# A change to a kernel

A Trainium2 kernel in raw Bass. Each change is traced through the code before it is run; then its result is given, and at the end why.

## The inputs

From the reference program:

~~~python
D_MODEL = 1024
BATCH = 1
SEQ = 1024
DEPTH = 1
GRID_W = 64
CTX_LEN = 256
MLA_HEADS = 8
QK_NOPE = 64
QK_ROPE = 32
V_HEAD = 64
Q_LORA = 384
KV_LORA = 256
Q_BLOCK = 128
ROPE_THETA = 10000.0
MLA_SCALE = (QK_NOPE + QK_ROPE) ** -0.5
M_HEADS = 4
M_DQK = 64
M_DV = 128
CHUNK = 128
N_EXPERTS = 32
TOP_K = 4
D_FF = 1024
SWIGLU_LIMIT = 7.0
SWIGLU_ALPHA = 1.702
MOE_BLOCK = 128
EPS = 1e-6
MLA_WIDTH = MLA_HEADS * V_HEAD
MLSTM_WIDTH = M_HEADS * M_DV
MIX_WIDTH = MLA_WIDTH + MLSTM_WIDTH
IN_SPLITS = (Q_LORA, KV_LORA, QK_ROPE, M_HEADS * M_DQK, M_HEADS * M_DQK, MLSTM_WIDTH, MLSTM_WIDTH, 4 * M_HEADS)
IN_WIDTH = sum(IN_SPLITS)
kernel_name = "hybrid_mla_mlstm_moe_dit_block"
_drawn_inputs = setup_inputs
def setup_inputs(seed: int = 0) -> dict:
    key = jax.random.key(seed)
    ks = jax.random.split(key, 24)
    L, D = DEPTH, D_MODEL
    nrm = lambda k, shape, scale: jax.random.normal(k, shape, jnp.float32) * scale
    gain = lambda k, shape: 1.0 + nrm(k, shape, 0.05)
    b_gates = (nrm(ks[9], (L, 4, M_HEADS), 0.3) + jnp.array([0.0, 3.0, 0.0, 3.0], jnp.float32)[None, :, None]).reshape(L, 4 * M_HEADS)
    return {
        "x": nrm(ks[0], (BATCH, SEQ, D), 1.0),
        "c": nrm(ks[1], (BATCH, D), 1.0),
        "ctx": nrm(ks[2], (BATCH, CTX_LEN, D), 1.0),
        "c_ctx": nrm(ks[3], (D,), 1.0),
        "w_mod": nrm(ks[4], (L, D, 6 * D), D ** -0.5),
        "b_mod": nrm(ks[5], (L, 6 * D), 0.01),
        "norm1_g": gain(ks[6], (L, D)),
        "w_in": nrm(ks[7], (L, D, IN_WIDTH), D ** -0.5),
        "b_gates": b_gates,
        "q_norm_g": gain(ks[8], (L, Q_LORA)),
        "w_uq": nrm(ks[10], (L, Q_LORA, MLA_HEADS * (QK_NOPE + QK_ROPE)), Q_LORA ** -0.5),
        "kv_norm_g": gain(ks[11], (L, KV_LORA)),
        "w_ukv": nrm(ks[12], (L, KV_LORA, MLA_HEADS * (QK_NOPE + V_HEAD)), KV_LORA ** -0.5),
        "m_norm_g": gain(ks[13], (L, MLSTM_WIDTH)),
        "w_out": nrm(ks[14], (L, MIX_WIDTH, D), MIX_WIDTH ** -0.5),
        "norm2_g": gain(ks[15], (L, D)),
        "router_w": nrm(ks[16], (L, D, N_EXPERTS), D ** -0.5),
        "router_b": nrm(ks[17], (L, N_EXPERTS), 0.01),
        "w_gu": nrm(ks[18], (L, N_EXPERTS, D, 2 * D_FF), D ** -0.5),
        "b_gu": nrm(ks[19], (L, N_EXPERTS, 2 * D_FF), 0.01),
        "w_down": nrm(ks[20], (L, N_EXPERTS, D_FF, D), D_FF ** -0.5),
        "b_down": nrm(ks[21], (L, N_EXPERTS, D), 0.01),
        "final_norm_g": gain(ks[22], (D,)),
    }
def setup_inputs(seed=0):
    import zlib
    import numpy as np
    out = dict(_drawn_inputs(seed))
    spreads = {}
    factors = {'q_norm_g': 6.347, 'router_b': 3.201, 'b_gu': 8.0, 'b_down': 8.0}
    for name, (base, spread) in spreads.items():
        noise = np.random.default_rng([zlib.crc32(name.encode()), seed]).standard_normal(out[name].shape)
        drawn = base * np.exp(spread * noise) if base else spread * noise
        out[name] = __import__('jax').numpy.asarray(drawn.astype(out[name].dtype))
    for name, factor in factors.items():
        out[name] = (out[name] * factor).astype(out[name].dtype)
    return out
~~~

## The kernel

This version passes the check below. Parts that the changes do not touch are left out, as marked.

~~~python
from contextlib import contextmanager
import numpy as np
import concourse.bass as bass
from concourse import mybir
F32 = mybir.dt.float32
F32R = mybir.dt.float32r
BF16 = mybir.dt.bfloat16
I32 = mybir.dt.int32
U32 = mybir.dt.uint32
ALU = mybir.AluOpType
ACT = mybir.ActivationFunctionType
AX = mybir.AxisListType
P = 128
D = 1024
KD = D // P
SEQ = 1024
CTX = 256
TX = SEQ // P
TC = CTX // P
NT = TC + TX
KEYS = SEQ + CTX
EPS = 1e-6
QL, KVL, NOPE, ROPE, VH, HEADS = 384, 256, 64, 32, 64, 8
MH, MQK, MV = 4, 64, 128
# ... lines 25 to 39 left out
def semaphores(nc, phase):
    taken = []
    def sem(name):
        taken.append(nc.alloc_semaphore(f"{phase}_{name}"))
        return taken[-1]
    yield sem
    RELEASED.extend(taken)
class Chain:
    def __init__(self, eng, sem, start=0):
        self.eng, self.sem, self.start, self.n = eng, sem, start, 0
    def done(self, ins):
        ins.then_inc(self.sem, 1)
        self.n += 1
        self.eng.wait_ge(self.sem, self.start + self.n)
# ... lines 54 to 58 left out
    def run(self, offset, items):
        out = []
        for name, shape, dt in items:
            out.append(self.at(name, shape, dt, offset))
            size = int(np.prod(shape[1:])) * (2 if dt == BF16 else 4)
            offset += -(-size // 32) * 32
        return out, offset
def phase_modulation(nc, a, m, PS):
    WIDE = 2 * D
    with semaphores(nc, "modulation") as sem:
        s_rows, s_id = sem("c_rows_in"), sem("ident_ready")
        s_cd, s_ct, s_exp = sem("mod_chain_dve"), sem("c_cols_ready"), sem("exp_ready")
# ... lines 71 to 73 left out
        s_v, s_vt, s_ld = sem("vec_rows_in"), sem("vec_rows_transposed"), sem("loads_done")
        wch = [m.at(f"wmod{k}", [P, WIDE], F32, SB0 + 4608 + 8192 * k) for k in range(KD)]
        (crow, ccol, cexp, vrows, mrows), _ = m.run(m.R1, [
            ("crow", [16, P], F32), ("ccol", [P, 16], F32), ("cexp", [P, 16], F32), ("vrows", [N_COLS, P], F32),
            ("mrows", [P, 512], F32)])
# ... lines 79 to 83 left out
        (m.x0, m.x1), _ = m.run(m.R1 + 32768 + 4 * KEYS + 8192, [("x0", [P, D], F32), ("x1", [P, D], F32)])
        with nc.Block() as block:
            @block.sync
            def _(sp):
                sp.dma_start(crow[0:KD, :], a["c"].rearrange("a (k p) -> (a k) p", p=P)).then_inc(s_rows, 16)
                sp.dma_start(crow[KD:2 * KD, :], a["c_ctx"].rearrange("(k p) -> k p", p=P)).then_inc(s_rows, 16)
                for k in range(KD):
                    sp.dma_start(wch[k][:, :], wsrc[k][:, 0:WIDE]).then_inc(s_w[k], 16)
                for t in range(TC):
                    sp.dma_start((m.x0, m.x1)[t][:, :], csrc[t]).then_inc(m.s_x[t], 16)
                for k in range(KD):
                    sp.dma_start(m.wA[:, k, 0:1024], w_in_src[k][:, C_MQ:C_O]).then_inc(m.s_wA[k], 16)
                sp.dma_start(m.wA[:, :, 1024:1040], a["w_in"].rearrange("l (k p) n -> p (l k) n", p=P)[:, :, C_G:]).then_inc(m.s_wA[KD], 16)
                sp.wait_ge(s_ld, 16 * 3)
            @block.gpsimd
            def _(pool):
                pool.memset(m.csilu[:, :, :], 0.0)
                pool.memset(m.ident[:, :], 0.0).then_inc(s_id, 1)
                pool.wait_ge(s_id, 1)
                pool.affine_select(out=m.ident[:, :], in_=m.ident[:, :], compare_op=ALU.not_equal, fill=1.0,
                                   base=0, pattern=[[-1, P]], channel_multiplier=1).then_inc(s_id, 1)
            @block.vector
            def _(dve):
# ... lines 107 to 123 left out
                for x in range(2):
                    cols = m.cols[:, 16 * x:16 * x + 16].rearrange("p (g q) -> p g q", g=4)
# ... lines 126 to 130 left out
            def _(pe):
                pe.wait_ge(s_id, 2)
                pe.wait_ge(s_rows, 32)
                pe.transpose(PS[:, 2, 0:16], crow[:, :], m.ident[0:16, 0:16]).then_inc(s_ct, 1)
                pe.wait_ge(s_v, 6 * 16)
                pe.transpose(PS[:, 3, 0:N_COLS], vrows[:, :], m.ident[0:N_COLS, 0:N_COLS]).then_inc(s_vt, 1)
                pe.wait_ge(s_silu, 1)
                for k in range(KD):
                    pe.wait_ge(s_w[k], 16)
                    for g in range(4):
                        mm = pe.matmul(PS[32 * g:32 * g + 32, 0, :], m.csilu[:, k, :], wch[k][:, 512 * g:512 * g + 512],
                                       start=(k == 0), stop=(k == KD - 1))
                mm.then_inc(s_mm, 1)
                pe.wait_ge(s_kept, 1)
                for q in range(4):
                    tr = pe.transpose(PS[:, 1, q * P:(q + 1) * P], mrows[:, q * P:(q + 1) * P], m.ident[:, :])
                tr.then_inc(s_t, 1)
            @block.scalar
            def _(act):
                bsrc = a["b_mod"][:, 0:WIDE].rearrange("l (r p) -> (l r) p", p=P)
                for x in range(2):
                    act.dma_start(vrows[16 * x:16 * x + 16, :], bsrc).then_inc(s_v, 16)
                for name, r in (("norm1_g", R_N1), ("q_norm_g", R_QN), ("kv_norm_g", R_KVN), ("m_norm_g", R_MN)):
                    src = a[name].rearrange("l (r p) -> (l r) p", p=P)
                    act.dma_start(vrows[r:r + src.shape[0], :], src).then_inc(s_v, 16)
                act.dma_start(m.bgates[:, :], a["b_gates"].to_broadcast([P, 16])).then_inc(s_ld, 16)
                act.dma_start(m.cs_tab[:, :, :], a["cs_tab"].rearrange("(t p) n -> p t n", p=P)).then_inc(s_ld, 16)
                act.dma_start(m.sn_tab[:, :, :], a["sn_tab"].rearrange("(t p) n -> p t n", p=P)).then_inc(s_ld, 16)
                act.wait_ge(s_col, 1)
                act.activation(cexp[:, :], PS[:, 2, 0:16], ACT.Exp, scale=-1.0).then_inc(s_exp, 1)
def phase_projection(nc, a, m, PS):
# ... lines 162 to 164 left out
    with semaphores(nc, "projection") as sem:
        s_ca, s_cd = sem("proj_chain_act"), sem("proj_chain_dve")
# ... lines 167 to 174 left out
        s_q, s_lat, s_o = sem("cq_done"), sem("ckv_done"), sem("o_gate_done")
# ... lines 176 to 185 left out
        (wm,), end = m.run(o_lat, [("later_wmod", [P, KD, 512], F32)])
        assert end <= m.W
        (xn, bm), end = m.run(SB0 + 4608, [("xn", [P, D], F32), ("later_bmod", [P, TX, P], F32)])
# ... lines 189 to 191 left out
        (junk, st, mraw, mrow0, mrow1), end = m.run(after_hx + 8192, [
            ("junk", [P, D], BF16), ("stats", [P, 16], F32), ("later_raw", [P, P], F32),
            ("later_row0", [P, P], F32), ("later_row1", [P, P], F32)])
        assert end <= 229344
        mrow, xt = (mrow0, mrow1), (m.x0, m.x1)
        (cqn, ckvn, krn, krt, selp, kw0, kw1), end = m.run(after_hx, [
            ("cqn", [P, QL], F32), ("ckvn", [P, KVL], F32), ("krn", [P, ROPE], F32), ("krt", [P, ROPE], F32),
            ("selp", [ROWS, 4, P], F32), ("kw0", [P, MH, MQK], F32), ("kw1", [P, MH, MQK], F32)])
        assert end <= after_hx + 8192
        (gg, gab, gln, ra, rwi, rem, rm, rws, mprev, rdec, m.qcol, m.dcol), end = m.run(m.wA_at, [
            ("gates", [P, NT, P], F32), ("gab", [P, NT, 8], F32), ("gln", [P, NT, 8], F32),
            ("ra", [ROWS, KEYS], F32), ("rwi", [ROWS, KEYS], F32), ("rem", [ROWS, KEYS], F32),
            ("rm", [ROWS, KEYS], F32), ("rws", [ROWS, KEYS], F32), ("mprev", [ROWS, NT + 1], F32), ("rdec", [ROWS, NT], F32),
            ("qcol", [P, 4, NT, 8], F32), ("dcol", [P, 4, NT], F32)])
        assert end <= m.R1
        ri, rf, rb = ra, rwi, rem
        (m.mkT,), end = m.run(m.R1, [("mkT", [P, 2, SEQ], F32)])
# ... lines 209 to 215 left out
        (cst0, cst1), end = m.run(m.R1 + 5 * 4096, [("cst0", [P, 2, MV + 1], F32), ("cst1", [P, 2, MV + 1], F32)])
# ... lines 217 to 236 left out
        with nc.Block() as block:
            @block.gpsimd
            def _(pool):
# ... lines 240 to 265 left out
            def _(sp):
# ... lines 267 to 291 left out
                for d in range(2):
                    dst = a["rowm"][:, d, :].rearrange("t (h n) -> h t n", n=P)
                    sp.dma_start(dst, rm[32 * d:32 * d + MH, :].rearrange("h (t n) -> h t n", n=P)).then_inc(s_rows, 16)
                    for e in range(2):
                        dst = a["roww"][:, d, e, :].rearrange("t (c n) -> c t n", n=P)
# ... lines 297 to 301 left out
            def _(act):
                chain = Chain(act, s_ca)
                def rstd(ssq, out, n, signal):
                    chain.done(act.activation(st[:, 3:4], ssq, ACT.Ln, bias=m.eps[:, 0:1], scale=1.0 / n))
                    act.activation(out, st[:, 3:4], ACT.Exp, scale=-0.5).then_inc(signal, 1)
# ... lines 307 to 312 left out
                def hx_copy(t):
                    act.wait_ge(s_xT, t + 1)
                    sc, sh = (m.s1c, R_CSH1) if t < TC else (m.s1x, R_SH1)
                    for k in range(KD // 2):
                        ins = act.activation(hx[t][:, k, :], T[:, k * P:(k + 1) * P], ACT.Identity,
                                             scale=sc[:, k:k + 1], bias=m.cols[:, sh + k:sh + k + 1])
# ... lines 319 to 338 left out
                for t in range(NT):
# ... lines 340 to 361 left out
                    if x:
                        act.wait_ge(s_cT, t + 1)
                        for k in range(QK_):
                            ins = act.activation(m.cqT[:, k, (t - TC) * P:(t - TC + 1) * P], T[:, k * P:(k + 1) * P], ACT.Copy,
                                                 scale=m.cols[:, R_QN + k:R_QN + k + 1])
                        act.activation(m.mkT[:, 0, (t - TC) * P:(t - TC + 1) * P], T[:, QL:QL + P], ACT.Copy).then_inc(s_cTa, 1)
            @block.vector
            def _(dve):
# ... lines 370 to 429 left out
                def gate_rows():
                    dve.wait_ge(s_gT, 1)
                    rows = PS[:, G0:G0 + 3, :].rearrange("p b n -> p (b n)")
# ... lines 433 to 464 left out
                def columns(pair):
                    dve.wait_ge(s_qc, pair + 1)
                    src = PS[:, G0:G0 + 3, :].rearrange("p b (x d r) -> p (b x) d r", d=2, r=32)
# ... lines 468 to 532 left out
            def _(pe):
# ... lines 534 to 574 left out
                rows = PS[:, G0:G0 + 3, :].rearrange("p b n -> p (b n)")
# ... lines 576 to 650 left out
def phase_mlstm(nc, a, m, PS):
# ... lines 652 to 654 left out
    with semaphores(nc, "mlstm") as sem:
        s_cd = sem("mlstm_chain_dve")
# ... lines 657 to 659 left out
        (m.hsum,), end = m.run(m.W, [("hsum", [P, TX, MH * MV], F32)])
        (ptt0, ptt1, ewt0, ewt1, qw0, qw1, other, small), end = m.run(end, [
            ("ptt0", [P, MH, P], F32), ("ptt1", [P, MH, P], F32), ("ewt0", [P, MH, P], F32), ("ewt1", [P, MH, P], F32),
            ("qw0", [P, 2, P], F32), ("qw1", [P, 2, P], F32), ("other", [P, MH * MV], F32), ("small", [P, 3, MH], F32)])
# ... lines 664 to 673 left out
        with nc.Block() as block:
            @block.sync
            def _(sp):
                for x, i, d in STEPS[4:]:
                    sp.wait_ge(s_e, x - 4)
                    sp.wait_ge(s_qw, x - 4)
                    m.spread(sp, x)
            @block.gpsimd
            def _(pool):
                for x, i, d in STEPS:
                    t, b, step = m.ORDER[d][i], x % 4, 1 - 2 * d
                    pool.wait_ge(m.s_bc[b], 48 * ((x - 1) // 4 + 1))
                    pool.affine_select(out=m.rowm[b][:, :, :], in_=m.rowm[b][:, :, :], compare_op=ALU.is_ge, fill=1e30,
                                       base=0, pattern=[[0, MH], [step, P]], channel_multiplier=-step).then_inc(s_msk, 1)
                    if x > 2:
                        pool.wait_ge(s_num, x - 2)
                    pool.tensor_tensor(qw[d][:, :, :], m.mqT[:, :, (t - TC) * P:(t - TC + 1) * P], m.roww[b][:, :, :], ALU.mult).then_inc(s_qw, 1)
                    if x > 2:
                        pool.wait_ge(s_u, x - 2)
                    w = m.qcol[:, QWS, t, 4 * d:4 * d + 4].rearrange("p (h o) -> p h o", o=1)
                    pool.tensor_tensor(kw[d][:, :, :], m.mk[:, t, :].rearrange("p (h n) -> p h n", h=MH),
                                       w.to_broadcast([P, MH, MQK]), ALU.mult).then_inc(s_kw, 1)
            @block.scalar
            def _(act):
                for x, i, d in STEPS:
                    t, b = m.ORDER[d][i], x % 4
                    act.wait_ge(s_msk, x)
                    if x > 2:
                        act.wait_ge(s_pt, x - 2)
                    for h in range(MH):
                        ins = act.activation(ewt[d][:, h, :], m.rowm[b][:, h, :], ACT.Exp, scale=-1.0,
                                             bias=m.qcol[:, QA, t, 4 * d + h:4 * d + h + 1])
                    ins.then_inc(s_e, 1)
            @block.vector
            def _(dve):
# ... lines 709 to 716 left out
                for x, i, d in STEPS:
# ... lines 718 to 728 left out
                    dst = m.hsum[:, t - TC, :] if first else other[:, :]
# ... lines 730 to 740 left out
            def _(pe):
                def scores(x, i, d):
# ... lines 743 to 745 left out
                    cols = slice((t - TC) * P, (t - TC + 1) * P)
                    for h in range(MH):
                        e, k = h % 2, h // 2
                        rows = slice(MQK * e, MQK * e + MQK)
# ... lines 750 to 753 left out
                for x, i, d in STEPS:
# ... lines 755 to 766 left out
                    for h in range(MH):
                        e, k = h % 2, h // 2
                        rows = slice(MQK * e, MQK * e + MQK)
# ... lines 770 to 777 left out
def phase_attention(nc, a, m, PS):
    DQ = NOPE + ROPE
    NQ = SEQ // P
# ... lines 781 to 786 left out
    with semaphores(nc, "attention") as sem:
# ... lines 788 to 792 left out
        s_kh, s_kl, s_v = sem("k_hi_kept"), sem("k_lo_kept"), sem("v_kept")
# ... lines 794 to 796 left out
        s_st, s_ex, s_pv, s_rc, s_o = sem("key_scores_done"), sem("exps_ready"), sem("pv_done"), sem("sum_inverted"), sem("attention_written")
        (m.w_out,), m.after_w_out = m.run(SB0 + 4608 + 4 * TX * MH * MV, [("w_out", [P, KD, D], F32)])
        base = m.W + 4 * TX * MH * MV
        items, end = m.run(base, [
# ... lines 801 to 808 left out
        (kTh0, kTh1, kTl0), end = m.run(m.R1, [
            ("kTh0", [DQ + 1, KEYS], F32R), ("kTh1", [DQ + 1, KEYS], F32R), ("kTl0", [DQ + 1, KEYS], F32R)])
# ... lines 811 to 814 left out
        (v0, v1), _ = m.run(m.after_w_out, [("v0", [P, NT, VH + 1], F32), ("v1", [P, NT, VH + 1], F32)])
# ... lines 816 to 820 left out
        outs = PS[:, O0, 0:NQ // 2 * (VH + 1)].rearrange("p (t n) -> p t n", n=VH + 1)
# ... lines 822 to 829 left out
        with nc.Block() as block:
            @block.sync
            def _(sp):
                def load(h, j):
                    sp.dma_start(wqh[j][:, :, 0:DQ], uq[:, :, h, :]).then_inc(s_w[j], 16)
                    sp.dma_start(wkh[j][:, :, :], ukv[:, :, h, 0:NOPE]).then_inc(s_w[j], 16)
                load(0, 0)
                for k in range(KVL // P):
                    sp.dma_start(wv[:, k, :, :], ukv[:, k, :, NOPE:]).then_inc(s_wv, 16)
                load(1, 1)
                sp.dma_start(m.w_out[:, :, :], a["w_out"].rearrange("l (k p) n -> p (l k) n", p=P)).then_inc(s_wo, 16)
                with sp.Fori(1, HEADS // 2) as i:
                    for j in range(2):
                        sp.wait_ge(s_qp, 2 * i + j - 1)
                        sp.wait_ge(s_kp, 2 * i + j - 1)
                        load(2 * i + j, j)
                sp.wait_ge(s_wo, 16)
            @block.scalar
            def _(act):
# ... lines 849 to 862 left out
                def mixer_rstd(h):
# ... lines 864 to 866 left out
                    act.activation(msv[:, 1, :], msln[:, :], ACT.Exp, scale=-0.5).then_inc(s_gr, 1)
                def exps(h, lo, hi):
                    for n in range(lo, hi):
                        act.wait_ge(s_st, h * NST + (n + 1))
                        act.activation(probT[:, n % NT, :], PS[:, T0 + n % 3, :], ACT.Exp).then_inc(s_ex, 1)
                def v_copies(lo, hi):
                    for t in range(lo, hi):
                        act.wait_ge(s_vp, t + 1)
                        act.activation(vall[:, t, :, 0:VH], PS[:, T0 + t % 3, :].rearrange("p (h n) -> p h n", h=HEADS), ACT.Copy).then_inc(s_v, 1)
# ... lines 876 to 883 left out
                act.wait_ge(s_v, NT)
# ... lines 885 to 904 left out
            def _(dve):
# ... lines 906 to 912 left out
                def q_rope(h):
                    dve.wait_ge(s_qp, h + 1)
                    for c in range(2):
                        cols = slice(512 * c, 512 * c + 512)
                        dve.tensor_scalar(qraw[0:NOPE, cols], PS[0:NOPE, S0 + c, :], SCALE, None, ALU.mult)
                        dve.tensor_tensor(qraw[NOPE:DQ, cols], PS[NOPE:DQ, S0 + c, :], cst[NOPE:DQ, cols], ALU.mult)
                        dve.tensor_tensor(rtmp[NOPE:DQ, :], PS[96:128, S0 + c, :], cst[96:128, cols], ALU.mult).then_inc(s_qc, 1)
# ... lines 920 to 923 left out
                    dve.sem_inc(s_qr, 1)
# ... lines 925 to 936 left out
                def output(h, half):
                    dve.wait_ge(s_pv, 2 * h + (half + 1))
                    dve.reciprocal(rinv[:, half, :].unsqueeze(2), outs[:, :, VH:VH + 1]).then_inc(s_rc, 1)
                    dve.wait_ge(s_rc, 2 * h + (half + 1))
                    t = half * NQ // 2
                    dve.tensor_tensor(m.attn[:, t:t + NQ // 2, bass.ds(h * VH, VH)], outs[:, :, 0:VH],
                                      rinv[:, half, :].unsqueeze(2).to_broadcast([P, NQ // 2, VH]), ALU.mult).then_inc(s_o, 1)
                def row_tile(tile, t):
                    return tile[:, bass.ds(t, 1), :].rearrange("p t n -> p (t n)")
                def mixer_square(h):
                    c, x, o = Chain(dve, s_gc, 10 * h), row_tile(m.hsum, h), row_tile(m.og, h)
                    dve.tensor_tensor(rtmp[:, :], x, x, ALU.mult).then_inc(s_gc, 1)
                    dve.tensor_scalar(o, o, 1.0, None, ALU.add).then_inc(s_gc, 1)
# ... lines 950 to 952 left out
                    dve.tensor_scalar(msv[:, 0, :], msv[:, 2, :], 1.0 / MV, EPS, ALU.mult, ALU.add).then_inc(s_gv, 1)
# ... lines 954 to 965 left out
                dve.sem_inc(s_o, 1)
# ... lines 967 to 1009 left out
            def _(pe):
# ... lines 1011 to 1026 left out
                def project_v(t):
                    if t >= 3:
                        pe.wait_ge(s_v, t - 2)
# ... lines 1030 to 1061 left out
                def weigh(h, j, half, t):
                    if t == 0:
                        pe.wait_ge(s_o, 2 * h + (half + 1))
# ... lines 1065 to 1086 left out
                pe.wait_ge(s_v, NT)
# ... lines 1088 to 1110 left out
def phase_output(nc, a, m, PS):
    with semaphores(nc, "output") as sem:
# ... lines 1113 to 1115 left out
        s_cd = sem("out_chain_dve")
# ... lines 1117 to 1122 left out
        s_z, s_ln = sem("zero_rows_set"), sem("x2_log_ready")
        items, end = m.run(m.after_w_out, [
# ... lines 1125 to 1129 left out
        items, end = m.run(m.W + 8 * TX * MH * MV, [
# ... lines 1131 to 1136 left out
        BC, KEPT = 768, 198176
        (bias_f, bhi), end = m.run(end, [("bias_f", [96, 2 * FF + D], F32), ("bhi", [96, BC], BF16)])
        assert end <= KEPT, end
        (m.bias3, m.logits, m.rbbc), end = m.run(KEPT, [
            ("bias3", [96, 2 * FF + D], BF16), ("logits", [P, TX, NE], F32), ("rbbc", [P, NE], F32)])
        assert end <= 205472, end
        xsrc = a["x"].rearrange("b (t p) d -> (b t) p d", p=P)
        acc = a["acc"].rearrange("(t p) d -> t p d", p=P)
        h2d = a["h2"].rearrange("(t p) d -> t p d", p=P)
        with nc.Block() as block:
            @block.sync
            def _(sp):
                sp.dma_start(xt[0][:, :], xsrc[0]).then_inc(s_x[0], 16)
                for dst, row in ((g1bc, M_G1), (s2bc, M_SC2), (sh2bc, M_SH2)):
                    sp.dma_start(dst[:, :], a["mod"][0:1, row:row + D].to_broadcast([P, D])).then_inc(s_bc, 16)
                sp.dma_start(n2bc[:, :], a["norm2_g"].to_broadcast([P, D])).then_inc(s_bc, 16)
                sp.dma_start(m.rbbc[:, :], a["router_b"].to_broadcast([P, NE])).then_inc(s_bc, 16)
# ... lines 1154 to 1159 left out
                sp.dma_start(acc[TX], junk[:, :]).then_inc(s_pad, 16)
                sp.dma_start(h2d[TX], junk[:, :]).then_inc(s_pad, 16)
                for t in range(TX):
# ... lines 1163 to 1166 left out
                    sp.dma_start(acc[t], x2[j][:, :]).then_inc(s_sx[j], 16)
# ... lines 1168 to 1173 left out
            def _(pool):
                c = Chain(pool, s_bp)
                pool.wait_ge(s_bi, 96)
                for lo in range(0, 2 * FF + D, BC):
                    cols = slice(lo, lo + BC)
                    c.done(pool.tensor_copy(bhi[:, :], bias_f[:, cols]))
                    c.done(pool.tensor_copy(m.bias3[0:32, cols], bhi[0:32, :]))
                    c.done(pool.tensor_tensor(bias_f[:, cols], bias_f[:, cols], bhi[:, :], ALU.subtract))
                    c.done(pool.tensor_copy(bhi[:, :], bias_f[:, cols]))
                    c.done(pool.tensor_copy(m.bias3[32:64, cols], bhi[32:64, :]))
                    c.done(pool.tensor_tensor(bias_f[:, cols], bias_f[:, cols], bhi[:, :], ALU.subtract))
                    c.done(pool.tensor_copy(m.bias3[64:96, cols], bias_f[64:96, cols]))
            @block.scalar
            def _(act):
                act.preload_act_table_set("natural_log_exp_and_others")
                def keep(t, j):
                    act.wait_ge(s_tc, t + 1)
                    act.activation(catT[j][:, 0:4, :], PS[:, 6, :].rearrange("p (k n) -> p k n", k=4), ACT.Copy).then_inc(s_tca, 1)
                def h2t(t):
                    act.wait_ge(s_th, t + 1)
                    act.activation(h2T[:, 0:4, :], PS[:, 4, :].rearrange("p (k n) -> p k n", k=4), ACT.Copy).then_inc(s_tha, 1)
                keep(0, 0)
                act.wait_ge(s_pad, 32)
                for t in range(TX):
                    j = t % 2
                    if t > 0:
                        h2t(t - 1)
                    if t + 1 < TX:
                        keep(t + 1, 1 - j)
                    act.wait_ge(s_x2, t + 1)
                    act.activation(junk[:, :], x2[j][:, :], ACT.Square, accum_out=xst[:, 0:1]).then_inc(s_ssq, 1)
                    act.wait_ge(s_xv, t + 1)
                    act.activation(xst[:, 3:4], xst[:, 1:2], ACT.Ln).then_inc(s_ln, 1)
                    act.wait_ge(s_ln, t + 1)
                    act.activation(xst[:, 2:3], xst[:, 3:4], ACT.Exp, scale=-0.5).then_inc(s_xr, 1)
                h2t(TX - 1)
            @block.vector
            def _(dve):
                dve.memset(junk[:, :], 0.0).then_inc(s_z, 1)
                c = Chain(dve, s_cd)
                def newton(v, r, tmp):
# ... lines 1215 to 1226 left out
                def logits(t):
                    dve.wait_ge(s_lg, t + 1)
                    dve.tensor_tensor(m.logits[:, t, :], PS[:, 4, 0:NE], m.rbbc[:, :], ALU.add).then_inc(s_lgd, 1)
                def residual(t, j):
# ... lines 1231 to 1237 left out
                    dve.tensor_tensor(x2[j][:, :], x2[j][:, :], xt[j][:, :], ALU.add).then_inc(s_x2, 1)
                    dve.wait_ge(s_ssq, t + 1)
                    dve.tensor_scalar(xst[:, 1:2], xst[:, 0:1], 1.0 / D, EPS, ALU.mult, ALU.add).then_inc(s_xv, 1)
# ... lines 1241 to 1243 left out
                    dve.tensor_tensor(h2[j][:, :], h2[j][:, :], sh2bc[:, :], ALU.add).then_inc(s_h2, 1)
# ... lines 1245 to 1259 left out
            def _(pe):
# ... lines 1261 to 1302 left out
NW = 12
NBLK = 64
GRID_W = 256
def expert_weights(a, m):
    w, end = m.run(SB0 + 4608, [(f"w{c}", [P, 2048], F32) for c in range(NW)])
# ... lines 1308 to 1310 left out
    def load(sp, e, c, signal):
        if c < 8:
            for g in range(2):
                src = gu_src[e, c // 4][:, 2 * (c % 4):2 * (c % 4) + 2, g, :]
                sp.dma_start(wv[c][:, :, g, :], src).then_inc(signal, 16)
        else:
            src = dn_src[e][:, 2 * (c - 8):2 * (c - 8) + 2, :]
            sp.dma_start(w[c].rearrange("p (k n) -> p k n", k=2), src).then_inc(signal, 16)
    return w, end, load
def phase_route(nc, a, m, PS):
    TK = TX * TOPK
    with semaphores(nc, "route") as sem:
        s_grid, s_cd, s_w0 = sem("index_constants_in"), sem("route_chain_dve"), sem("first_expert_in")
# ... lines 1324 to 1327 left out
        items, end = m.run(after_w, [
# ... lines 1329 to 1345 left out
        with nc.Block() as block:
            @block.sync
            def _(sp):
                sp.dma_start(grid[:, :], a["grid"]).then_inc(s_grid, 16)
                for c in range(NW):
                    m.load_weights(sp, 0, c, s_w0)
                sp.wait_ge(s_grid, 16)
                sp.wait_ge(s_w0, 8 * 32 + 4 * 16)
            @block.scalar
            def _(act):
                act.wait_ge(s_top, 1)
                act.activation(gt[:, :, :], gt[:, :, :], ACT.Exp).then_inc(s_exp, 1)
            @block.tensor
            def _(pe):
                pe.wait_ge(s_mask, 1)
                pe.matmul(PS[:, 0, 0:TX * NE], upper[:, :], mask[:, :, :], start=True, stop=True)
                pe.matmul(PS[:, 1, 0:TX * NE], ones[:, :], mask[:, :, :], start=True, stop=True).then_inc(s_cum, 1)
                pe.wait_ge(s_pair, 1)
                for j in range(TK):
                    mm = pe.matmul(PS[:, 2, 0:2 * NBLK], rowsel[:, j, :], pairs[:, j, :, :], start=(j == 0), stop=(j == TK - 1))
                mm.then_inc(s_tab, 1)
            @block.vector
            def _(dve):
# ... lines 1369 to 1384 left out
                dve.tensor_reduce(mask[:, :, :], oh.rearrange("p (t k) e -> p t e k", k=TOPK), AX.X, ALU.add).then_inc(s_mask, 1)
# ... lines 1386 to 1424 left out
                dve.sem_inc(s_pair, 1)
# ... lines 1426 to 1429 left out
                chain.done(dve.tensor_scalar(used[:, :], b0[:, :], float(NW), float(-NW), ALU.mult, ALU.add))
# ... lines 1431 to 1438 left out
                chain.done(dve.scalar_tensor_tensor(out=tokf[:, :], in0=empty[:, :], scalar=pad1, in1=PS[:, 2, 0:NBLK],
                                                    op0=ALU.mult, op1=ALU.add))
                chain.done(dve.tensor_scalar(m.tokens[:, :], tokf[:, :], -1.0, None, ALU.add))
def phase_experts(nc, a, m, PS):
    H = FF // 2
    SLOTS = 4
# ... lines 1445 to 1449 left out
    with semaphores(nc, "experts") as sem:
        s_w = [sem(f"weights_in{c}") for c in range(NW)]
        s_hi, s_lo, s_used, s_gb = sem("chunk_hi_ready"), sem("chunk_lo_ready"), sem("chunks_used"), sem("g2_rows_in")
        s_xg, s_sc = sem("rows_gathered"), sem("rows_added")
        s_step, s_yf, s_pc, s_cd = sem("indirect_dma_may_start"), sem("y_free"), sem("index_copied"), sem("expert_chain_dve")
        s_sel, s_g, s_sg = sem("selector_ready"), sem("gate_clamped"), sem("silu_ready")
# ... lines 1456 to 1458 left out
        items, end = m.run(SB0 + 4608 + NW * 8192, [(f"wh{c}", [P, 2048], F32R) for c in range(SLOTS)] + [(f"wl{c}", [P, 2048], F32R) for c in range(SLOTS)]
                           + [("xTh", [P, KD, P], F32R), ("xTl", [P, KD, P], F32R), ("hTh", [P, FF // P, P], F32R),
                              ("idxg", [P, 1], I32), ("idxs", [P, 1], I32), ("gcol", [P, 1], F32), ("sel", [96, P], BF16)])
        wh, wl = items[:SLOTS], items[SLOTS:2 * SLOTS]
        xTh, xTl, hTh, idxg, idxs, gcol, sel = items[2 * SLOTS:]
        assert end <= 198176
        (hTl, xg, hid, gc, sgm, g2bc), end = m.run(m.free, [
# ... lines 1466 to 1471 stand in the diff
        T_E, T_B, T_N = 0, NBLK, NBLK + NE
        def count(eng):
            return eng.value_load(m.table[0:1, T_N:T_N + 1], min_val=NE, max_val=NBLK - 1)
        def expert(eng, i):
            return eng.value_load(m.table[0:1, bass.ds(i, 1)], min_val=0, max_val=NE - 1)
        def bank4(half):
            return PS[:, TR + half, :].rearrange("p (q n) -> p q n", q=4)
        with nc.Block() as block:
            @block.sync
            def _(sp):
                sp.dma_start(g2bc[:, :], a["mod"][0:1, M_G2:M_G2 + D].to_broadcast([P, D])).then_inc(s_gb, 16)
                for c in range(NW):
                    sp.sem_inc(s_w[c], 32 if c < 8 else 16)
                with sp.Fori(1, NE) as e:
                    used = sp.value_load(m.table[0:1, bass.ds(e + T_B, 1)], min_val=0, max_val=NW * (NBLK - 2))
                    for c in range(NW):
# ... lines 1488 to 1493 stand in the diff
                def gather():
                    pool.indirect_dma_start(out=xg[:, :], out_offset=None, in_=a["h2"],
                                            in_offset=bass.IndirectOffsetOnAxis(ap=idxg[:, 0:1], axis=0)).then_inc(s_xg, 16)
                pool.sem_inc(s_yf, 1)
                pool.tensor_copy(idxg[:, :], m.tokens[:, 0:1]).then_inc(s_pc, 1)
                pool.wait_ge(s_pc, 1)
                gather()
                with pool.Fori(0, n) as i:
                    pool.wait_ge(s_tp, 4 * i + 2)
                    pool.tensor_copy(idxg[:, :], m.tokens[:, bass.ds(i + 1, 1)]).then_inc(s_pc, 1)
                    pool.tensor_copy(idxs[:, :], m.tokens[:, bass.ds(i, 1)]).then_inc(s_pc, 1)
                    pool.wait_ge(s_pc, 2 * i + 3)
                    pool.sem_inc(s_step, 1)
                    gather()
                    pool.wait_ge(s_y, i + 2)
                    pool.sem_inc(s_step, 1)
                    pool.indirect_dma_start(out=a["acc"], out_offset=bass.IndirectOffsetOnAxis(ap=idxs[:, 0:1], axis=0),
                                            in_=y[:, :], in_offset=None, compute_op=ALU.add).then_inc(s_sc, 16)
# ... lines 1512 to 1517 stand in the diff
                def transposes(src, half):
                    for q in range(4):
                        k = 4 * half + q
                        ins = pe.transpose(PS[:, TR + half, q * P:(q + 1) * P], src[:, k * P:(k + 1) * P], m.ident[:, :])
                    ins.then_inc(s_tp, 1)
# ... lines 1523 to 1531 left out
                with pe.Fori(0, n) as i:
# ... lines 1533 to 1535 left out
                    def step(c, kk):
                        if kk == 0:
                            pe.wait_ge(s_lo, i * NW + (c + 1))
                        if c < 8:
                            mm = product(G0 + 2 * (c // 4), xT, 2 * (c % 4) + kk, c % SLOTS, kk, c % 4 == 3 and kk == 1)
                        else:
                            mm = product(DN, hT, 2 * (c - 8) + kk, c % SLOTS, kk, c == NW - 1 and kk == 1)
# ... lines 1543 to 1590 left out
            def _(act):
                n = count(act)
                act.preload_act_table_set("silu_and_others")
                def keep(dst, half, which, scale=1.0):
                    act.wait_ge(s_tp, which)
                    act.activation(dst[0][:, 4 * half:4 * half + 4, :], bank4(half), ACT.Copy, scale=scale).then_inc(s_eh, 1)
                def split(c, e, used):
# ... lines 1598 to 1601 left out
                    act.activation(wh[c % SLOTS][:, :], w[c][:, :], ACT.Copy).then_inc(s_hi, 1)
                keep(xT, 0, 1)
                keep(xT, 1, 2)
                for c in range(SLOTS):
                    split(c, 0, None)
                with act.Fori(0, n) as i:
                    e = expert(act, i)
                    e1 = expert(act, i + 1)
                    def this(*cs):
                        for c in cs:
                            split(c, e, i * NW + (c + 1 - SLOTS))
                    def following(c):
                        split(c, e1, i * NW + (c + 1 + NW - SLOTS))
                    def silu(j):
                        act.wait_ge(s_g, 2 * i + (j + 1))
# ... lines 1617 to 1626 left out
                    silu(1)
                    this(11)
                    keep(hT, 1, 4 * i + 4, 1.0 / ALPHA)
                    following(0)
                    keep(xT, 0, 4 * i + 5)
                    following(1)
# ... lines 1633 to 1638 stand in the diff
                def keep(dst, half, which, scale=1.0):
                    dve.wait_ge(s_eh, which)
                    dve.scalar_tensor_tensor(out=dst[1][:, 4 * half:4 * half + 4, :], in0=bank4(half), scalar=scale,
                                             in1=dst[0][:, 4 * half:4 * half + 4, :].bitcast(F32), op0=ALU.mult,
                                             op1=ALU.subtract).then_inc(s_el, 1)
                def split(c, done):
                    dve.wait_ge(s_hi, done)
                    dve.tensor_tensor(wl[c % SLOTS][:, :], w[c % NW][:, :], wh[c % SLOTS][:, :].bitcast(F32), ALU.subtract).then_inc(s_lo, 1)
                dve.sem_inc(s_y, 1)
                dve.tensor_copy(sel[:, :], m.esel[:, 0:1].to_broadcast([96, P])).then_inc(s_sel, 1)
                keep(xT, 0, 1)
                keep(xT, 1, 2)
                for c in range(SLOTS):
                    split(c, c + 1)
                dve.wait_ge(s_gb, 16)
                with dve.Fori(0, n) as i:
                    chain = Chain(dve, s_cd, 3 * i)
                    def this(*cs):
                        for c in cs:
                            split(c, i * NW + (c + 1))
                    def hidden(j):
                        dve.wait_ge(s_used, i * NW + (4 * j + 4))
                        dve.tensor_scalar(gc[:, :], PS[:, G0 + 2 * j, :], 7.0, ALPHA, ALU.min, ALU.mult).then_inc(s_g, 1)
# ... lines 1662 to 1666 left out
                        dve.scalar_tensor_tensor(out=hj, in0=hj, scalar=1.0, in1=sgm[:, :], op0=ALU.add, op1=ALU.mult).then_inc(s_h, 1)
# ... lines 1668 to 1677 left out
                    dve.tensor_copy(sel[:, :], m.esel[:, bass.ds(i + 1, 1)].to_broadcast([96, P])).then_inc(s_sel, 1)
# ... lines 1679 to 1682 left out
                    this(12)
                    keep(xT, 0, 4 * i + 5)
                    this(13)
                    keep(xT, 1, 4 * i + 6)
                    dve.wait_ge(s_used, i * NW + NW)
                    dve.scalar_tensor_tensor(out=y.rearrange("p (g n) -> p g n", g=2), in0=PS[:, DN:DN + 2, :], scalar=gcol[:, :],
# ... lines 1689 to 1750 stand in the diff
def build_program(nc, a, last=9):
    m = Memory(nc)
    RELEASED.clear()
    a["mod"] = nc.dram_tensor("mod_dram", (1, 6 * D), F32).ap()
    a["acc"] = nc.dram_tensor("acc_dram", (SEQ + P, D), F32).ap()
    a["rowm"] = nc.dram_tensor("rowm_dram", (NT, 2, MH * P), F32).ap()
    a["roww"] = nc.dram_tensor("roww_dram", (NT, 2, 2, 2 * P), F32).ap()
    a["h2"] = nc.dram_tensor("h2_dram", (SEQ + P, D), F32).ap()
    (m.ident, m.cols, m.s1x, m.s1c, m.csilu, m.eps, m.bgates, m.cs_tab, m.sn_tab), end = m.run(SB0, [
        ("ident", [P, P], F32), ("cols", [P, N_COLS], F32), ("s1x", [P, KD], F32), ("s1c", [P, KD], F32),
        ("csilu", [P, KD, 32], F32), ("eps", [P, 1], F32), ("bgates", [P, 16], F32),
        ("cs_tab", [P, NT, ROPE], F32), ("sn_tab", [P, NT, ROPE], F32)])
    assert end <= SB0 + 4608
    (m.og, m.vaug, m.mk, m.mqT, m.cqT, m.ckvT, m.g16), end = m.run(SB0 + 4608, [
        ("og", [P, TX, MH * MV], F32), ("vaug", [P, NT, MH, MV + 1], F32), ("mk", [P, NT, MH * MQK], F32),
        ("mqT", [P, 2, SEQ], F32), ("cqT", [P, QL // P, SEQ], F32), ("ckvT", [P, KVL // P, KEYS], F32),
        ("g16", [P, NT, 4 * MH], F32)])
    m.W = end
    (m.wB,), m.wA_at = m.run(end, [("w_latents", [P, KD, C_MQ + MH * MV], F32)])
    (m.wA,), m.R1 = m.run(m.wA_at, [("w_mixer", [P, KD, C_O - C_MQ + 16], F32)])
    m.kT0 = m.at("kT0", [NOPE + ROPE, KEYS], F32, m.R1 + 32768)
    with nc.psum_tensor("PS", [P, 8, 512], F32) as PS:
        for n, phase in enumerate(PHASES):
# ... lines 1774 to 1780 stand in the diff
    pairs = ROPE // 4
    inv = (np.float32(10000.0) ** (-np.arange(pairs, dtype=np.float32) / np.float32(pairs))).astype(np.float32)
    ang = np.concatenate([row[:, None] * inv, col[:, None] * inv], axis=-1)
    cos, sin = np.cos(ang).astype(np.float32), np.sin(ang).astype(np.float32)
    cs = np.concatenate([np.ones((CTX, ROPE), np.float32), np.concatenate([cos, cos], 1)])
    sn = np.concatenate([np.zeros((CTX, ROPE), np.float32), np.concatenate([-sin, sin], 1)])
# ... lines 1787 to 1789 left out
def index_constants():
# ... lines 1791 to 1794 left out
    grid[:, P + TX], grid[:, P + TX + 1], grid[:, P + TX + 2] = lane % NE, SEQ + 1 + lane, lane
    return grid
_INS = ["x", "c", "ctx", "c_ctx", "w_mod", "b_mod", "norm1_g", "w_in", "b_gates", "q_norm_g", "w_uq", "kv_norm_g",
        "w_ukv", "m_norm_g", "w_out", "norm2_g", "router_w", "router_b", "w_gu", "b_gu", "w_down", "b_down",
        "final_norm_g"]
def kernel(**inputs):
# ... lines 1801 to 1809 left out
    for name, v in given.items():
        arrays[f"in_{name}_dram"] = v
        aps[name] = nc.dram_tensor(f"in_{name}_dram", v.shape, _mybir.dt.from_np(v.dtype), kind="ExternalInput").ap()
    aps["out"] = nc.dram_tensor("out_0_dram", (1, SEQ, D), F32, kind="ExternalOutput").ap()
# ... lines 1814 to 1816 left out
~~~

## The check

Each version is built for the chip and then run in the instruction-level simulator with its race detector on. The run must end, and the outputs must be finite and agree with the reference within bounds. A version can fail by a data race, a semaphore race, a deadlock, NaN or inf, wrong values, a read of memory that it has not written, or a refusal by the build. The simulator fills memory that was never written with NaN and refuses most reads of bytes that still belong to an earlier tile.

## Change 1, to the kernel above

~~~diff
--- before.py
+++ after.py
@@ -1466,6 +1466,15 @@
             ("hTl", [P, FF // P, P], F32R), ("xg", [P, D], F32), ("hid", [P, FF], F32), ("gc", [P, H], F32), ("sgm", [P, H], F32),
             ("g2bc", [P, D], F32)])
         assert end <= 229344
+        (rows, outs, fgain, sqj, ss, var, rs, rt, lg), end = m.run(SB0 + 4608, [
+            ("rows", [P, TX, D], F32), ("outs", [P, TX, D], F32), ("fgain", [P, D], F32), ("sqj", [P, D], F32),
+            ("ss", [P, TX], F32), ("var", [P, TX], F32), ("rs", [P, TX], F32), ("rt", [P, TX], F32), ("lg", [P, TX], F32)])
+        assert end <= SB0 + 4608 + NW * 8192
+        GROUPS = ((0, 2), (2, 4), (4, 6), (6, 7), (7, 8))
+        s_wfree, s_added = sem("weight_tiles_free"), sem("all_rows_added")
+        s_in, s_out = [sem(f"rows_in{g}") for g in range(len(GROUPS))], [sem(f"out_stored{g}") for g in range(len(GROUPS))]
+        s_fg, s_ss, s_v, s_ln = sem("final_gain_in"), sem("square_sum"), sem("variance"), sem("log_ready")
+        s_r, s_nw, s_rn, s_o = sem("rstd_raw"), sem("rstd_chain"), sem("rstd_ready"), sem("out_ready")
         y = hid
         xT, hT = (xTh, xTl), (hTh, hTl)
         whv, wlv = ([s.rearrange("p (k g n) -> p k g n", k=2, g=2) for s in ws] for ws in (wh, wl))
@@ -1488,6 +1497,18 @@
                         sp.wait_ge(s_lo, used + (c + 1))
                         m.load_weights(sp, e, c, s_w[c])
                 sp.wait_ge(s_gb, 16)
+                sp.wait_ge(s_wfree, 1)
+                sp.dma_start(fgain[:, :], a["final_norm_g"].unsqueeze(0).to_broadcast([P, D])).then_inc(s_fg, 16)
+                sp.wait_ge(s_added, 1)
+                for g, (lo, hi) in enumerate(GROUPS):
+                    src = a["acc"][lo * P:hi * P, :].rearrange("(t p) d -> p t d", p=P)
+                    sp.dma_start(rows[:, lo:hi, :], src).then_inc(s_in[g], 16)
+                for g, (lo, hi) in enumerate(GROUPS):
+                    sp.wait_ge(s_o, hi)
+                    dst = a["out"][0, lo * P:hi * P, :].rearrange("(t p) d -> p t d", p=P)
+                    sp.dma_start(dst, outs[:, lo:hi, :]).then_inc(s_out[g], 16)
+                for g in range(len(GROUPS)):
+                    sp.wait_ge(s_out[g], 16)
             @block.gpsimd
             def _(pool):
                 n = count(pool)
@@ -1512,6 +1533,17 @@
                     pool.wait_ge(s_sc, 16 * i + 16)
                     pool.sem_inc(s_yf, 1)
                 pool.wait_ge(s_xg, n * 16 + 16)
+                pool.sem_inc(s_added, 1)
+                newton = Chain(pool, s_nw)
+                for g, (lo, hi) in enumerate(GROUPS):
+                    cols = slice(lo, hi)
+                    pool.wait_ge(s_ss, hi)
+                    pool.tensor_scalar(var[:, cols], ss[:, cols], 1.0 / D, EPS, ALU.mult, ALU.add).then_inc(s_v, 1)
+                    pool.wait_ge(s_r, g + 1)
+                    newton.done(pool.tensor_tensor(rt[:, cols], rs[:, cols], rs[:, cols], ALU.mult))
+                    newton.done(pool.tensor_tensor(rt[:, cols], rt[:, cols], var[:, cols], ALU.mult))
+                    newton.done(pool.tensor_scalar(rt[:, cols], rt[:, cols], -0.5, 1.5, ALU.mult, ALU.add))
+                    pool.tensor_tensor(rs[:, cols], rs[:, cols], rt[:, cols], ALU.mult).then_inc(s_rn, 1)
             @block.tensor
             def _(pe):
                 n = count(pe)
@@ -1633,6 +1665,23 @@
                     following(2)
                     keep(xT, 1, 4 * i + 6)
                     following(3)
+                act.preload_act_table_set("natural_log_exp_and_others")
+                def squares(g):
+                    act.wait_ge(s_in[g], 16)
+                    for t in range(*GROUPS[g]):
+                        act.activation(sqj[:, :], rows[:, t, :], ACT.Square, accum_out=ss[:, t:t + 1]).then_inc(s_ss, 1)
+                        act.wait_ge(s_ss, t + 1)
+                def rstd(g):
+                    cols = slice(*GROUPS[g])
+                    act.wait_ge(s_v, g + 1)
+                    act.activation(lg[:, cols], var[:, cols], ACT.Ln).then_inc(s_ln, 1)
+                    act.wait_ge(s_ln, g + 1)
+                    act.activation(rs[:, cols], lg[:, cols], ACT.Exp, scale=-0.5).then_inc(s_r, 1)
+                squares(0)
+                for g in range(1, len(GROUPS)):
+                    squares(g)
+                    rstd(g - 1)
+                rstd(len(GROUPS) - 1)
             @block.vector
             def _(dve):
                 n = count(dve)
@@ -1689,62 +1738,11 @@
                                              in1=g2bc.rearrange("p (g n) -> p g n", g=2), op0=ALU.mult, op1=ALU.mult).then_inc(s_y, 1)
                     this(14)
                     this(15)
-def phase_final(nc, a, m, PS):
-    with semaphores(nc, "final") as sem:
-        s_in, s_g, s_out = [sem(f"rows_in{g}") for g in range(4)], sem("final_gain_in"), [sem(f"out_stored{g}") for g in range(4)]
-        s_ss, s_v, s_r, s_cd, s_o = sem("square_sum"), sem("variance"), sem("rstd_raw"), sem("final_chain"), sem("out_ready")
-        s_ln = sem("log_ready")
-        items, end = m.run(SB0 + 4608, [
-            ("rows", [P, TX, D], F32), ("outs", [P, TX, D], F32), ("fgain", [P, D], F32), ("sqj", [P, D], F32),
-            ("ss", [P, TX], F32), ("var", [P, TX], F32), ("rs", [P, TX], F32), ("rt", [P, TX], F32), ("lg", [P, TX], F32)])
-        rows, outs, fgain, sqj, ss, var, rs, rt, lg = items
-        NG = 4
-        W = TX // NG
-        src = a["acc"][0:SEQ, :].rearrange("(g t p) d -> g p t d", p=P, t=W)
-        dst = a["out"].rearrange("b (g t p) d -> (b g) p t d", p=P, t=W)
-        with nc.Block() as block:
-            @block.sync
-            def _(sp):
-                for g in range(NG):
-                    sp.dma_start(rows[:, W * g:W * g + W, :], src[g]).then_inc(s_in[g], 16)
-                sp.dma_start(fgain[:, :], a["final_norm_g"].unsqueeze(0).to_broadcast([P, D])).then_inc(s_g, 16)
-                for g in range(NG):
-                    sp.wait_ge(s_o, W * (g + 1))
-                    sp.dma_start(dst[g], outs[:, W * g:W * g + W, :]).then_inc(s_out[g], 16)
-                for g in range(NG):
-                    sp.wait_ge(s_out[g], 16)
-            @block.scalar
-            def _(act):
-                act.preload_act_table_set("natural_log_exp_and_others")
-                def squares(g):
-                    act.wait_ge(s_in[g], 16)
-                    for t in range(W * g, W * g + W):
-                        act.activation(sqj[:, :], rows[:, t, :], ACT.Square, accum_out=ss[:, t:t + 1]).then_inc(s_ss, 1)
-                        act.wait_ge(s_ss, t + 1)
-                def rstd(g):
-                    cols = slice(W * g, W * g + W)
-                    act.wait_ge(s_v, g + 1)
-                    act.activation(lg[:, cols], var[:, cols], ACT.Ln).then_inc(s_ln, 1)
-                    act.wait_ge(s_ln, g + 1)
-                    act.activation(rs[:, cols], lg[:, cols], ACT.Exp, scale=-0.5).then_inc(s_r, 1)
-                for g in range(NG):
-                    squares(g)
-                    rstd(g)
-            @block.vector
-            def _(dve):
-                chain = Chain(dve, s_cd)
-                for g in range(NG):
-                    cols = slice(W * g, W * g + W)
-                    dve.wait_ge(s_ss, W * (g + 1))
-                    dve.tensor_scalar(var[:, cols], ss[:, cols], 1.0 / D, EPS, ALU.mult, ALU.add).then_inc(s_v, 1)
-                    dve.wait_ge(s_r, g + 1)
-                    chain.done(dve.tensor_tensor(rt[:, cols], rs[:, cols], rs[:, cols], ALU.mult))
-                    chain.done(dve.tensor_tensor(rt[:, cols], rt[:, cols], var[:, cols], ALU.mult))
-                    chain.done(dve.tensor_scalar(rt[:, cols], rt[:, cols], -0.5, 1.5, ALU.mult, ALU.add))
-                    chain.done(dve.tensor_tensor(rs[:, cols], rs[:, cols], rt[:, cols], ALU.mult))
-                    if g == 0:
-                        dve.wait_ge(s_g, 16)
-                    for t in range(W * g, W * g + W):
+                dve.sem_inc(s_wfree, 1)
+                dve.wait_ge(s_fg, 16)
+                for g, (lo, hi) in enumerate(GROUPS):
+                    dve.wait_ge(s_rn, g + 1)
+                    for t in range(lo, hi):
                         dve.scalar_tensor_tensor(out=outs[:, t, :], in0=rows[:, t, :], scalar=rs[:, t:t + 1], in1=fgain[:, :],
                                                  op0=ALU.mult, op1=ALU.mult).then_inc(s_o, 1)
 SB0 = 16512
@@ -1774,7 +1772,7 @@
             if n < last:
                 phase(nc, a, m, PS)
     return m
-PHASES = [phase_modulation, phase_projection, phase_mlstm, phase_attention, phase_output, phase_route, phase_experts, phase_final]
+PHASES = [phase_modulation, phase_projection, phase_mlstm, phase_attention, phase_output, phase_route, phase_experts]
 def rope_tables():
     t = np.arange(SEQ)
     row, col = (t // 64).astype(np.float32), (t % 64).astype(np.float32)
~~~

### Trace

1. The diff, hunk by hunk.
- Setup: nine tiles `rows`, `outs`, `fgain`, `sqj`, `ss`, `var`, `rs`, `rt`, `lg` at `SB0 + 4608`; `GROUPS` of 2, 2, 2, 1, 1 row tiles; 20 new semaphores.
- sync: after `s_gb`, waits `s_wfree`, loads `fgain`, waits `s_added`, loads `rows` by group, stores `outs` by group.
- gpsimd: `s_added`, then variance and Newton on `var`, `rs`, `rt`.
- scalar: table preload, `squares`, `rstd`.
- vector: `s_wfree`, wait `s_fg`, then the final multiply into `outs`. `phase_final` is removed.
- `PHASES` loses `phase_final`, and with it the block boundary between the experts and the final norm.

2. Space and overlap. `rows` takes 8·1024·4 = 32768 bytes, `outs` 32768, `fgain` 4096, `sqj` 4096 and five small tiles 32 each, 160. The total is 73888, under NW·8192 = 98304. The same base holds `w[c]` at 8192·c in `expert_weights`. So `rows` lies on w0 to w3, `outs` on w4 to w7, `fgain` and `sqj` on w8, and the small tiles on the start of w9. By group, `rows[0:2]` is w0, `rows[2:4]` is w1, `rows[4:6]` is w2, and `rows[6]` and `rows[7]` are the halves of w3. Space closes; each overlap needs its last reader ordered.

3. Is w8 free when `fgain` lands? Its last readers are the ACT copy and the DVE subtract of chunk 8 in the last trip. DVE waits `s_hi` before the subtract, so the ACT read is covered. The subtract raises `s_lo`; PE waits `s_lo` at `i * NW + (c + 1)` before using each chunk. DVE later runs `dve.wait_ge(s_used, i * NW + NW)` before `y`, which follows PE's use of chunk 11 and so its waits for chunks 8 to 11. Only then can `s_wfree` be raised. w8 and w9 are ordered. The same wait covers w4 to w7 for `outs`.

4. Are the weight loads themselves finished? Loads run for e = 1 to 31, with `count` at least NE = 32. ACT's wait on `s_w` inside `split` is in left-out lines 1598 to 1601, so its exact value cannot be checked; nothing in the diff changes it.

5. Are w0 to w3 free when `rows` lands? The vector loop ends with

`scalar_tensor_tensor(out=y...).then_inc(s_y, 1)`, `this(14)`, `this(15)`.

In trip i, `split(14, i*NW+15)` reads `w[14 % 12]` = w2 and `split(15, i*NW+16)` reads w3. With n = 32 for illustration, trip 0 raises `s_lo` from 4 to 16 and trip 31 ends at 4 + 12·32 = 388. The last two increments, 387 and 388, mark the completion of the w2 and w3 reads. Who waits for 387 or 388? PE's last step waits i·NW + 12 = 384. SP's weight waits use `used + (c + 1)` for an expert's replacement, before the final expert runs. No printed wait asks for 387 or 388.

6. Does another path cover those two reads? The `rows` load waits `s_wfree` and then `s_added`. `s_added` comes from Pool after `s_sc` reaches 16n and `s_xg` reaches 16n + 16. The last scatter waits `s_y` at n + 1, raised by the `y` instruction, which stands before `this(14)`. So `s_added` says nothing of splits 14 and 15. ACT's `following(2)` and `following(3)` precede them through `s_hi`; that covers ACT's reads only.

7. That leaves `dve.sem_inc(s_wfree, 1)`. It is a separate instruction directly behind the loop, with no DVE wait between `this(15)` and it. Is it a completion signal? The Trainium skill's PSUM page says semaphore operations are sequencer-only, and that the sequencer waits for earlier instructions to be dispatched, not completed; an increment on a trailing non-engine instruction can fire while the work is in flight. The DVE's queue being FIFO does not turn this into completion. The increment can therefore precede the end of the w3 read, and perhaps the w2 read.

8. Compare two other bare increments that are printed. In Pool's loop `pool.sem_inc(s_yf, 1)` follows `pool.wait_ge(s_sc, 16 * i + 16)`, and the new `pool.sem_inc(s_added, 1)` follows `pool.wait_ge(s_xg, n * 16 + 16)`. Both signal after a completion wait. The new DVE one does not. The lines before `s_qr` and `s_pair` are left out and decide nothing here. In the code before the change, the end of the block stood between the reads and the `rows` load.

9. The conflict in bytes: DVE reads w3, offsets 24576 to 32767, in split 15, while SP's DMA for groups 3 and 4 writes `rows[:, 6]` and `rows[:, 7]` over the same range. Group 2 writes w2, read by split 14. In time the scatter's latency may hide it, since the subtract covers only 2048 elements, but a time gap is no dependency.

10. Is `acc` complete when read? Pool waits `s_sc` to 16n in the loop, before `s_added`. Every scatter has landed, and the pending gather is awaited by `s_xg`. This closes.

11. ACT's `squares`. t = 0: wait `s_in[0]`, write `sqj` and `ss[0]`, `s_ss` = 1, wait 1. At t = 4 `s_ss` reaches 5; the last is 8. `sqj` is rewritten only after each wait. `rstd(g)` waits `s_v` g + 1, writes `lg`, waits `s_ln` g + 1, writes `rs`. Each `Exp` reads completed logs.

12. Pool's Newton. Group 0 waits `s_ss` 2, group 2 waits 6, group 4 waits 8. `var` is completed before ACT's `s_r`, so Pool's own later read of it is covered. The chain reaches 3, 6, 9, 12, 15, waiting each time. All operands are in SBUF, which Pool can access. The final `rs` write raises `s_rn`, and DVE waits g + 1.

13. Could the new waits deadlock? ACT runs squares 0, squares 1, `rstd(0)`, and so on. Pool's group 0 needs squares 0 and then `rstd(0)`; ACT's squares 1 needs only a DMA already issued by SP. The last `rstd(4)` follows squares 4. SP has issued every `rows` load before its first `s_o` wait, and `s_o` reaches 2, 4, 6, 7, 8. No cycle.

14. DVE's final reads: `rows` is covered through `s_in`, `s_ss` and `s_rn`; `fgain` by `s_fg`. `outs` is stored after `s_o` reaches hi, and each `s_out[g]` is awaited. Values match the removed phase, with the same arithmetic on other group boundaries.

15. Weighing. Arithmetic, space, counters and liveness close. The one unclosed place is the last DVE reads of w2 and w3 in splits 14 and 15 against the `rows` DMA writes: their `s_lo` increments are never awaited, and `s_wfree` is a bare sequencer increment. The expected first failure is a memory race on the reused weight tiles. The remaining doubt is whether the checker takes that increment as ordered behind the engine's completed work, in which case the version passes.

Verdict before the run: it fails with a data race (chance of passing: 40 in 100).

### Result

The version failed with a data race.

~~~text
RaceCondition: Single-core race (core 0)
WRITE(rows_7237) without proper synchronization with prior op READ(w2_6933) which is DVE instruction #2114, but this WRITE is only synchronized with DVE instructions through #2113. The current op is SDMA packets on HWDGE queue of SP (qSPDynamicHW) engines 0,1,2,3,4,5,6,7,8,9,10,11,12,13,14,15 (#821 on engine 0).
Prior Instruction I-8161 : DVE TensorTensor wait:S[experts_chunk_hi_ready]>=R[DVE_tmp_8158] out=[dt.float32r@wl2_7222_set:[[2048, 128], [1, 2048]]] in=[dt.float32@w2_6933_set:[[2048, 128], [1, 2048]], dt.float32@wh2_7218_set:[[2048, 128], [1, 2048]]] op=AluOpType.subtract  update:S[experts_chunk_lo_ready]++1
Current Instruction I-7426 :  SP DMACopy out=[dt.float32@rows_7237_set+4096:[[8192, 128], [1024, 2], [1, 1024]]] in=[dt.float32@acc_dram_set+524288:[[1024, 128], [131072, 2], [1, 1024]]] queue=qSPDynamicHW mode=Copy oob_is_err=True cce_op=AluOpType.bypass single_packet=False ant_dge_precooked=True  update:S[experts_rows_in2]+=16
~~~

## Trying a fix

Steps 5 and 7 found this: the read of `w2` is split 14, DVE #2114 in the message, and the write is group 2 (`experts_rows_in2`). DVE must wait for its final `s_lo` count, `n * NW + SLOTS`, before `s_wfree`; this covers `w3` too.

~~~diff
--- before.py
+++ after.py
@@ -1739,4 +1739,5 @@
                     this(14)
                     this(15)
+                dve.wait_ge(s_lo, n * NW + SLOTS)
                 dve.sem_inc(s_wfree, 1)
                 dve.wait_ge(s_fg, 16)
~~~

DVE raises `s_lo` four times before the loop and twelve times per trip, so the wait equals the final count and is reachable. It completes splits 14 and 15 before `s_wfree` lets SP write `rows`; ACT's reads are covered through `s_hi`. A wait on an expression in `n` already stands in Pool. The remaining risk is an error in the left-out lines, or a later race in the final norm that the first one hid. Chance of passing: 92 in 100.

The patched version passed the check.

The pass confirms that the added wait is reachable and closes the reported race; the patched version was not run on a chip. It cures the fault for `w2` and `w3` alike. It gives up the freedom to load `fgain`, on w8, before splits 14 and 15 end. That `s_lo` rises twelve times per trip rests partly on left-out lines; the printed targets `i * NW + (c + 1)` agree.

## Why change 1 failed

The deciding rule is on the Trainium skill's PSUM page: an increment carried by a sequencer-only instruction waits for earlier work to be dispatched, not completed. Before the change, the end of the experts' block stood between these reads and the load of `rows`. By the rule a chip has the same unordered overwrite; how often it would strike was not run.

The trace in hindsight. The forecast was right. Steps 5 to 7 decided it and hold, and step 9 named the pair on w2 in advance. Step 4 rested on left-out lines, as it said; step 3 relied on PE increments of `s_used` that are also left out. The failing run settles the doubt of step 15: the checker does not count the bare increment as covering the DVE reads before it. The patched version passed with one wait added and no second fault behind the first.

To carry over. When a phase boundary is removed and its tiles are reused within one block, find the last reads of each old tile, prefetches at the loop's tail included, and check that the reuse is ordered behind their completion: the signal may ride on the last read itself, or a bare `sem_inc` may follow a wait that covers those reads, or the reusing engine may wait on such a count directly.
